# A change to a kernel

A Trainium2 kernel in Tile. Each change is traced through the code before it is run; then its result is given, and at the end why.

## The inputs

From the reference program:

~~~python
D_MODEL = 1024
BATCH = 1
SEQ = 2048
DEPTH = 2
DEC_BATCH = 8
DEC_SEQ = 1
PAST_LEN = 2048
PAGE_SIZE = 128
N_ATTN_LAYERS = (DEPTH + 1) // 2
N_DELTA_LAYERS = DEPTH // 2
MIX_W = D_MODEL
EPS = 1e-6
POOL_WINDOWS = (2, 4, 8, 16)
POOL_GROUPS = 4
POOL_W = MIX_W // 4
POOL_GC = POOL_W // POOL_GROUPS
POOL_PREFIX = max(POOL_WINDOWS) - 1
DIFF_W = MIX_W - POOL_W
DIFF_DV = 128
DIFF_HEADS = DIFF_W // DIFF_DV
DIFF_DH = DIFF_DV // 2
ROPE_THETA = 10000.0
Q_BLOCK = 128
DELTA_W = (3 * MIX_W) // 4
DELTA_DK = 128
DELTA_DV = 128
DELTA_HEADS = DELTA_W // DELTA_DV
CONV_WIDTH = 4
CONV_CH = 3 * DELTA_W
DELTA_CHUNK = 64
SG_W = MIX_W - DELTA_W
SG_GROUPS = 4
SG_GC = SG_W // SG_GROUPS
SG_CHUNK = 128
IN_E = POOL_W + 3 * DIFF_W + MIX_W
IN_O = CONV_CH + 2 * SG_W + 2 * DELTA_HEADS + MIX_W
kernel_name = 'pool_diffattn_gdn_sgmlp_hybrid_step'
~~~

The reference program's inputs, by name, type and shape:

~~~text
x_prompt: float32 [1, 2048, 1024]
x_sample: float32 [8, 1, 1024]
cache_k: float32 [1, 160, 128, 12, 64]
cache_v: float32 [1, 160, 128, 6, 128]
state_pool: float32 [1, 8, 15, 256]
state_conv: float32 [1, 8, 3, 2304]
state_delta: float32 [1, 8, 6, 128, 128]
page_table: int32 [8, 16]
norm_w: float32 [2, 1024]
w_in_e: float32 [1, 1024, 3584]
w_out_e: float32 [1, 1024, 1024]
pool_w: float32 [1, 4, 64, 64]
pool_scale: float32 [1, 256]
qn_w: float32 [1, 64]
kn_w: float32 [1, 64]
lam_qk: float32 [1, 4, 64]
subln_w: float32 [1, 128]
w_in_o: float32 [1, 1024, 3852]
w_out_o: float32 [1, 1024, 1024]
conv_w: float32 [1, 4, 2304]
a_log: float32 [1, 6]
dt_bias: float32 [1, 6]
onorm_w: float32 [1, 128]
vnorm_w: float32 [1, 4, 64]
w_s: float32 [1, 4, 128, 128]
b_s: float32 [1, 4, 128]
~~~

## The kernel

This version passes the check below. Parts that the changes do not touch are left out, as marked.

~~~python
import math
from contextlib import ExitStack, nullcontext
import numpy as np
import concourse.bass as bass
import concourse.tile as tile
from concourse import mybir
from concourse.bass import ds
from concourse.masks import make_identity
F32 = mybir.dt.float32
F32R = mybir.dt.float32r
BF16 = mybir.dt.bfloat16
I32 = mybir.dt.int32
AF = mybir.ActivationFunctionType
ALU = mybir.AluOpType
AX = mybir.AxisListType
PSUM = bass.MemoryType.PSUM
DRAM = bass.MemoryType.DRAM
P = 128
D = 1024
NT = 2048
NS = 8
NH = 6
EPS = 1e-6
NEG = -1.0e30
LAM0 = 0.8 - 0.6 * math.exp(0.0)
HALF = 1024
PAST = 2048
PAGE = 128
KT = 8
SUB = ((0, 384), (384, 384), (768, 256))
QSUB = ((0, 512), (512, 256), (768, 256))
CSUB = ((0, 342), (342, 342), (684, 340))
HW = 4 + HALF + NS
T0, T1, T2 = 4, 6, 6
VA, VB, CB = 2, 5, 14
VS, SA = "P", 2
TS = 12
PC = 1
P3 = (4, 5, 6, 7, 0, 1, 2, 3, 8, 9, 10, 11, 12, 13, 14, 15)
T5 = 4
BO, BR, BU = 2, 2, 4
DORD = (("out", 6), ("step", 5), ("merge16", 3), ("merge", 3), ("front", 1), ("blocks", 1), ("load", 0))
SP = 0
AT = dict(sc="XXDA", tr="Y", pv="B", ot="C")
W1, W2, WA, WB, WC = "P", "D", "P", "PD", "PD"
DE = "PDPPPPP"
CM = 1
BQ, QB, GB, AB = 1, 5, 1, 4
PRIO = dict(delta=1000)
OD = dict(acc="XXD", fr="C", dm="Y", rr="A", do="B", oo="B", side="C", gv0="XXD", gv1="XXD")
PB, TB = 9, 6
W0 = 4, 4, 2
WT = 0
SG, SQ, SV = 1, (1, 1, 1, 1), 3
JOBS = ("q01 q2 g0 k0 g1 p s k1 k2 g2 v0 g3 v1 g4 m v2 g5 g67".split(),
        "v01 q0 q1 g0 q2 g1 k0 g2 p s k1 g3 k2 g4 m v2 g5 g67".split())
class Net:
    def __init__(self, tc, I, O, stop=99):
        self.tc, self.nc, self.I, self.O, self.stop = tc, tc.nc, I, O, stop
        self.root = ExitStack()
        self.const = self.pool(self.root, "const", 1)
        self.sides, self.pace, self.nturn = {}, PC, 0
        self.dram = self.pool(self.root, "dram", 1, DRAM)
        self.ps, self.nbank = self.pool(self.root, "ps", 1, PSUM), {}
    def pool(self, st, name, bufs, space=None, side=None):
        kw = {} if space == DRAM else dict(reuse_waits="tile")
        if space is not None:
            kw["space"] = space
        if side is not None:
            kw["side"] = side
        return st.enter_context(self.tc.tile_pool(name=name, bufs=bufs, **kw))
    def bank(self, kind, *shape):
        tags = self.banks[kind]
        i = self.nbank.get(kind, 0)
        self.nbank[kind] = i + 1
        tag = tags[i % len(tags)]
        t = self.ps.tile([P, 512], F32, tag=tag, name=kind, bufs={"X": 2, "Y": 2}.get(tag, 1))
        n = int(np.prod(shape))
        return t[:, :n] if len(shape) == 1 else t[:, :n].rearrange(
            "p (a b) -> p a b" if len(shape) == 2 else "p (a b c) -> p a b c", **dict(zip("bc", shape[1:])))
    def constants(self):
        nc, I, c = self.nc, self.I, self.const
        self.ident = c.tile([P, P], F32, name="ident")
        make_identity(nc, self.ident)
        self.identb = c.tile([P, P], BF16, name="identb")
        make_identity(nc, self.identb)
        self.ones = c.tile([P, P], F32, name="ones")
        nc.gpsimd.memset(self.ones, 1.0)
        self.mhalf = c.tile([P, 1], F32, name="mhalf")
        nc.gpsimd.memset(self.mhalf, -0.5)
        self.eps = c.tile([P, 1], F32, name="eps")
        nc.gpsimd.memset(self.eps, EPS)
        self.ln2 = c.tile([P, 1], F32, name="ln2")
# ... lines 94 to 96 left out
    def act_set(self, i):
        nc = self.nc
        nc.scalar.add_instruction(mybir.InstLoadActFuncSet(
            name=nc.get_next_instruction_name(), act_func_set_id=i, ins=[], outs=[]))
    def rstd(self, ms, eps=EPS):
        if self.logs and eps == EPS:
            n = ms.shape[0]
            self.nc.scalar.activation(ms, ms, AF.Ln, bias=self.eps[:n])
            self.nc.scalar.activation(ms, ms, AF.Exp, scale=-0.5)
            return
        g = self.nc.gpsimd
        if eps:
            g.tensor_scalar(ms, ms, eps, None, ALU.add)
        g.tensor_tensor(ms, ms, self.mhalf[:ms.shape[0]].broadcast_to(list(ms.shape)), ALU.pow)
    def h_tile(self, src, layer, dst, n, pool, jpool, x=None, keep=None):
        nc = self.nc
        h = pool.tile([P, 4 + HALF], F32, tag="hx", name="hx")[:, :D]
        junk = h
        if x is None:
            x = h
            nc.sync.dma_start(x[:n], src)
            junk = jpool.tile([P, D], BF16, tag="hj", name="hj", bufs=1)
        ss = pool.tile([P, 1], F32, tag="hss", name="hss")
# ... lines 120 to 131 left out
    def split(self, hi, lo, src):
        self.nc.scalar.copy(hi, src)
        self.nc.vector.tensor_tensor(lo, src, hi.bitcast(F32), ALU.subtract)
    def w_unit(self, src, width):
        nc = self.nc
        n = 4 * width if width > P else 1024
        hi = self.wp.tile([P, n], F32R, tag="whi", name="whi", bufs=self.wbufs[0])
        lo = self.wp.tile([P, n], F32R, tag="wlo", name="wlo", bufs=self.wbufs[1])
        raw = self.wp.tile([P, n], F32, tag="wraw", name="wraw", bufs=self.wbufs[2])
        nc.sync.dma_start(raw, src)
        nc.scalar.copy(hi, raw)
        e = (nc.gpsimd, nc.vector)["PD".index(self.wsplit[self.turn() % len(self.wsplit)])]
        e.tensor_tensor(lo, raw, hi.bitcast(F32), ALU.subtract)
        r = lambda t: t.rearrange("p (k c) -> p k c", c=width)
        return r(hi), r(lo)
    def stream(self, srcs, ahead=2):
        q, srcs = [], list(srcs)
        def more():
            if srcs:
                q.append(self.w_unit(*srcs.pop(0)))
        for _ in range(ahead):
            more()
        def nxt():
            more()
            return q.pop(0)
        return nxt
    def mm3(self, out, ah, al, bh, bl, first, last):
        mm = self.nc.tensor.matmul
        mm(out, ah, bh, start=first, stop=False)
        mm(out, ah, bl, start=False, stop=False)
        mm(out, al, bh, start=False, stop=last)
    def tm_block(self, out, tok, units):
        for k in range(KT):
            wh, wl = units[k // 4]
            self.mm3(out, tok[0][:, k, :], tok[1][:, k, :], wh[:, k % 4, :], wl[:, k % 4, :],
                     k == 0, k == KT - 1)
    def fm_block(self, out, unit, tok):
        wh, wl = unit
        for k in range(KT):
            self.mm3(out, wh[:, k, :], wl[:, k, :], tok[0][:, k, :], tok[1][:, k, :],
                     k == 0, k == KT - 1)
    def big_pair(self, s, n):
        tag = "s" if n == 256 else "b"
        bufs = self.bigs[tag]
        w = 264 if n == 256 else n
        return [self.big.tile([P, KT, w], F32R, tag=tag + e, name=tag + e, bufs=bufs) for e in "hl"]
    def h_subs(self, half, ns, sub=QSUB):
        subs = []
        for s, (t0, n) in enumerate(sub):
            hi, lo = self.big_pair(s, n)
            m = ns if s == 2 else 0
            subs.append((hi[:, :, :n + m], lo[:, :, :n + m], half * HALF + t0, n, m))
        return subs
    def h_half(self, half, layer, src, src_s, pool, jpool, sub=SUB):
        subs = self.h_subs(half, NS if src_s is not None else 0, sub)
        for t in range(8):
            r0 = half * HALF + t * P
            self.h_tile(src[r0:r0 + P, :], layer, self.tok_tile(subs, t), P, pool, jpool)
            self.tick(self.pace)
        if src_s is not None:
            hi, lo = subs[2][:2]
            self.h_tile(src_s, layer, (hi[:, :, 256:], lo[:, :, 256:]), NS, pool, jpool)
        return subs
    def tok_tile(self, subs, t):
        for hi, lo, t0, n, ns in subs:
            o = t * P - t0 % HALF
            if 0 <= o < n:
                return hi[:, :, o:o + P], lo[:, :, o:o + P]
    def rope_tables(self):
        nc, I = self.nc, self.I
        self.qkw = self.c0.tile([P, 2, 2, 64], F32, name="qkw")
        for j, nm in enumerate(("qn_w", "kn_w")):
            w = I[nm]
            nc.sync.dma_start(self.qkw[:, j, 0, :], w.broadcast_to([P, 64]))
            for o in (0, 32):
                nc.gpsimd.tensor_copy(self.qkw[:, j, 1, o:o + 32], self.qkw[:, j, 0, 32 - o:64 - o])
        nc.gpsimd.tensor_scalar(self.qkw[:, 0], self.qkw[:, 0], 0.125, None, ALU.mult)
    def rope_half(self, pool, half, j):
        nc, I = self.nc, self.I
        t = pool.tile([P, 8, 2, 64], F32, tag="rope", name="rope", bufs=1)
        nc.sync.dma_start(t, I["rope"][half * HALF:(half + 1) * HALF].rearrange("(t p) s d -> p t s d", p=P))
        for s in range(2):
            nc.gpsimd.tensor_tensor(t[:, :, s, :], t[:, :, s, :],
                                    self.qkw[:, j, s:s + 1, :].broadcast_to([P, 8, 64]), ALU.mult)
        return t
    def qk_norm_rope(self, pool, ps, C, S, np_, nt, ng):
# ... lines 218 to 221 left out
        sq = pool.tile([P, n, 64], F32, tag="qsq", name="qsq")[:np_]
        nc.scalar.activation(sq, flat, AF.Square, scale=0.125)
        ss = pool.tile([P, n], F32, tag="qss", name="qss")[:np_]
        nc.vector.tensor_reduce(ss, sq, AX.X, ALU.add)
        a = pool.tile([P, n, 64], F32, tag="qxn", name="qxn")[:np_]
        a4 = a.rearrange("p (t g) d -> p t g d", t=nt)
        nc.vector.tensor_tensor(a4, x4, C[:, :, None, :].broadcast_to([np_, nt, ng, 64]), ALU.mult)
        b = pool.tile([P, n, 64], F32, tag="qb", name="qb")[:np_]
# ... lines 230 to 234 left out
        r = pool.tile([P, n, 64], F32, tag="qr", name="qr", bufs=3)[:np_]
# ... lines 236 to 239 left out
    def in_even(self):
        self.t5 = 5
        self.wbufs, self.wsplit = W0, WA
        self.banks = dict(acc="XXDAB", tr="Y", h="Y", side="C")
        nc, I, O = self.nc, self.I, self.O
        st = ExitStack()
# ... lines 246 to 249 left out
        nw0 = self.pool(st, "nw0", 1).tile([P, D], F32, name="nw0")
# ... lines 251 to 257 left out
        f = lambda nm, sh, dt=F32: dr.tile(sh, dt, name=nm)
# ... lines 259 to 264 left out
        W = I["w_in_e"]
        for half in range(2):
# ... lines 267 to 273 left out
            for j in JOBS[half]:
                if j[0] in "qkv":
                    kind = "qkv".index(j[0])
                    if kind < 2 and j[1] == "0":
                        rope = self.rope_half(qk, half, kind)
                        if half == 0:
                            srope = qk.tile([NS, 1, 2, 64], F32, tag="srope", name="srope")
# ... lines 281 to 306 left out
    def gate0(self, g, unit, sub, bank, pool):
        hi, lo, t0, n, ns = sub
        ps = self.bank(bank, 512)
        self.fm_block(ps[:, :n + ns], unit, (hi, lo))
        self.silu2_store(pool, ps, self.sg, g * P, t0, n, ns)
    def qkv_block(self, half, kind, cb, tp, subs, units, rope, wk):
# ... lines 313 to 320 left out
        if kind == 2:
            v = wk.tile([P, 2, 256], F32, tag="qr", name="vf", bufs=3)
# ... lines 323 to 327 left out
        if kind == 1:
            nc.sync.dma_start(rows(O["new_k_prompt"]), r)
        pt = self.bank("tr", 2, 2, P)
        for hh in range(2):
            for i in range(2):
                nc.tensor.transpose(pt[:, hh, i, :], r[:, i, hh * P:hh * P + P], self.ident)
        hi = wk.tile([P, 2, 2, P], F32R, tag="vh", name="qhi")
        lo = wk.tile([P, 2, 2, P], F32R, tag="vl", name="qlo")
# ... lines 336 to 340 left out
    def qkv_sample(self, kind, cb, sub, units, srope, wk):
# ... lines 342 to 344 left out
        if kind == 2:
            r = wk.tile([P, 1, 256], F32, tag="qr", name="sv", bufs=3)[:NS]
# ... lines 347 to 371 left out
    def pool_in(self, half, subs, nxt, wk):
        nc, I, O = self.nc, self.I, self.O
        if half == 0:
            pw = self.c0
            self.pw = pw.tile([P, 2, P], F32, name="pw")
# ... lines 377 to 380 left out
            self.psc = pw.tile([P, 2], F32, name="psc")
            nc.sync.dma_start(self.psc, I["pool_scale"][0].rearrange("(t p) -> p t", p=P), allow_slow_non_contiguous=True)
            nc.vector.tensor_scalar(self.psc, self.psc, 0.5, None, ALU.mult)
            self.icnt = pw.tile([P, 2, 16], F32, name="icnt")
            nc.sync.dma_start(self.icnt, I["icnt"])
            self.iw = pw.tile([P, 2], F32, name="iw")
            nc.sync.dma_start(self.iw, I["iw"])
            self.uhalo = pw.tile([P, 2, 16], F32, name="uhalo")
            nc.gpsimd.memset(self.uhalo, 0.0)
            self.us = pw.tile([P, 2, NS * 16], F32, name="us")
# ... lines 391 to 393 left out
        for g in range(2):
            unit = nxt()
            u = wk.tile([P, 16 + HALF], F32, tag="u", name="u", bufs=2)
# ... lines 397 to 412 left out
    def pool_sums(self, half, utiles, wk, hp):
        nc = self.nc
        for g in range(2):
            u = utiles[g]
            w1, w2 = (2, 4) if g == 0 else (8, 16)
            s = hp.tile([P, 16 + HALF], F32, tag="hx", name="us")
            L = 16 + HALF
            nc.gpsimd.tensor_tensor(s[:, 1:], u[:, 1:], u[:, :L - 1], ALU.add)
            cur, sh = s, 2
            while sh < w2:
                if sh == w1:
                    nx = hp.tile([P, 16 + HALF], F32, tag="hx", name="us")
                    nc.gpsimd.tensor_tensor(nx[64:, 2 * sh - 1:], cur[64:, 2 * sh - 1:], cur[64:, sh - 1:L - sh], ALU.add)
                    nc.gpsimd.tensor_copy(nx[:64, 16:], cur[:64, 16:])
                else:
                    nx = hp.tile([P, 16 + HALF], F32, tag="hx", name="us")
                    nc.gpsimd.tensor_tensor(nx[:, 2 * sh - 1:], cur[:, 2 * sh - 1:], cur[:, sh - 1:L - sh], ALU.add)
                cur, sh = nx, sh * 2
            if half == 0:
                d16 = wk.tile([P, 16], F32, tag="d16", name="d16")
                nc.vector.tensor_tensor(d16, cur[:, 16:32], self.icnt[:, g, :], ALU.mult)
                nc.vector.tensor_tensor(d16, d16, u[:, 16:32], ALU.subtract)
            nc.vector.scalar_tensor_tensor(u[:, 16:], cur[:, 16:], self.iw[:, g:g + 1], u[:, 16:], ALU.mult, ALU.subtract)
            if half == 0:
                nc.vector.tensor_copy(u[:, 16:32], d16)
    def pool_mix(self, half, utiles, wk):
# ... lines 439 to 441 left out
        for g in range(2):
# ... lines 443 to 449 left out
            if half == 0:
                sd = wk.tile([P, NS], F32, tag="sd", name="sd")
                for hf, w in enumerate((w1, w2)):
                    pp = slice(hf * 64, hf * 64 + 64)
                    nc.vector.tensor_reduce(sd[pp], us[pp, g, :, 16 - w:16], AX.X, ALU.add)
                nc.vector.scalar_tensor_tensor(sd, sd, self.iw[:, g:g + 1], us[:, g, :, 15], ALU.mult, ALU.subtract)
                ps = acc()
                nc.tensor.matmul(ps[:, :NS], self.pw[:, g, :], sd, start=True, stop=True)
                a = wk.tile([P, NS], F32, tag="sa", name="sa")
# ... lines 459 to 461 left out
    NJ = PAST // PAGE
    def page(self, pool, cache, b, j):
        nc = self.nc
        t = pool.tile([P, 768], F32, tag="kp", name="kp", bufs=3)
        i = b * self.NJ + j
        with self.tc.issue_after(self.mark):
            r = nc.sync.value_load(self.tab[0:1, i:i + 1], min_val=0, max_val=cache.shape[1] - 1)
        nc.sync.dma_start(t, cache[0, ds(r, 1)].rearrange("o p h d -> (o p) (h d)"))
        return t
    def store(self, dst, src):
        self.mark = self.nc.sync.dma_start(dst, src).ins
    def sample_scores(self, pool):
        nc, I, NJ = self.nc, self.I, self.NJ
        one = lambda sh, nm: pool.tile(sh, F32, name=nm, bufs=1)
        sc = one([P, NS, NJ, 12], "sc")
        for b in range(NS):
            qb = pool.tile([P, 768], F32, tag="qb", name="qb", bufs=1)
            nc.sync.dma_start(qb, self.svec[0, b:b + 1, :].broadcast_to([P, 768]))
            for j in range(NJ):
                k = self.page(pool, I["cache_k"], b, j)
                (nc.vector if j % 3 == 2 else nc.gpsimd).tensor_tensor(k, k, qb, ALU.mult)
                nc.vector.tensor_reduce(sc[:, b, j, :], k.rearrange("p (h d) -> p h d", d=64), AX.X, ALU.add)
                yield
        qn, kn = (pool.tile([P, 768], F32, tag="kp", name="qkn", bufs=3)[:NS] for _ in range(2))
# ... lines 486 to 490 left out
        sd = self.dram.tile([NS, 12], F32, name="snew")
# ... lines 492 to 494 left out
        mp = one([P, NS, 12], "mp")
        nc.vector.tensor_reduce(mp, sc.rearrange("p b j h -> p b h j"), AX.X, ALU.max)
        mpf = mp.rearrange("p b h -> p (b h)")
        pt = self.bank("side", P)
# ... lines 499 to 507 left out
        for b in range(NS):
            nc.vector.tensor_tensor(sc[:, b], sc[:, b], mp[:, b:b + 1, :].broadcast_to([P, NJ, 12]), ALU.subtract)
        nc.scalar.activation(sc, sc, AF.Exp)
        nc.vector.tensor_tensor(sn, sn, mp, ALU.subtract)
        nc.scalar.activation(sn, sn, AF.Exp)
        ls = one([P, NS, 12], "ls")
        nc.vector.tensor_reduce(ls, sc.rearrange("p b j h -> p b h j"), AX.X, ALU.add)
        pl = self.bank("side", P)
        nc.tensor.matmul(pl[:, :96], self.ones, ls.rearrange("p b h -> p (b h)"), start=True, stop=True)
        nc.vector.tensor_tensor(ls.rearrange("p b h -> p (b h)"), pl[:, :96], sn.rearrange("p b h -> p (b h)"), ALU.add)
        nc.vector.reciprocal(ls, ls)
        l2 = ls.rearrange("p b (h c) -> p b h c", c=2)
        nc.vector.tensor_scalar(l2[:, :, :, 1], l2[:, :, :, 1], self.nlam, None, ALU.mult)
        yield
        tmp = one([P, NJ, NH], "atmp")
        for b in range(NS):
            s4 = sc[:, b].rearrange("p j (h c) -> p j h c", c=2)
            cb = lambda c: l2[:, b:b + 1, :, c].broadcast_to([P, NJ, NH])
            nc.vector.tensor_tensor(self.at[:, b], s4[:, :, :, 0], cb(0), ALU.mult)
# ... lines 527 to 533 left out
        ad = self.dram.tile([NS, NH], F32, name="anew")
        nc.sync.dma_start(ad.rearrange("b h -> (b h)")[None, :], an[0:1].rearrange("p b h -> p (b h)"))
        nc.sync.dma_start(self.an8, ad)
    def sample_values(self):
        nc, I, NJ = self.nc, self.I, self.NJ
        od = self.dram.tile([NS, 768], F32, name="osamp")
        h3 = lambda a: a.rearrange("p (h d) -> p h d", d=P)
        for b in range(NS):
            acc = self.sv.tile([P, 768], F32, tag="sacc", name="sacc", bufs=1)
# ... lines 543 to 559 left out
            row = self.sv.tile([P, 768], F32, tag="kp", name="srow", bufs=3)[0:1]
# ... lines 561 to 566 left out
        o, v = (self.sv.tile([P, 768], F32, tag="kp", name="so", bufs=3)[:NS] for _ in range(2))
# ... lines 568 to 573 left out
        ss = self.sv.tile([NS, NH], F32, name="sss", bufs=1)
# ... lines 575 to 580 left out
        of = self.sv.tile([P, NH, NS], F32, name="sof", bufs=1)
        nc.vector.tensor_scalar(of, pt, self.sub_w, None, ALU.mult)
        nc.sync.dma_start(self.cat[256:, NT:].rearrange("(h p) t -> p h t", p=P), of)
    def sample_out(self, pool, hp):
        nc, I = self.nc, self.I
        x = hp.tile([P, 4 + HALF], F32, tag="hx", name="smx")[:NS, :D]
        nc.sync.dma_start(x, I["x_sample"][:, 0, :])
        cg = hp.tile([P, 4 + HALF], F32, tag="hx", name="smcg")[:, :2 * KT * NS]
# ... lines 589 to 591 left out
        hi, lo = (pool.tile([P, KT, NS], F32R, name=nm, bufs=1) for nm in ("smh", "sml"))
        nc.vector.tensor_tensor(c, c, g, ALU.mult)
        nc.vector.tensor_copy(hi, c)
        nc.vector.tensor_tensor(lo, c, hi.bitcast(F32), ALU.subtract)
        for cb in range(4):
            cs = slice(cb * 256, cb * 256 + 256)
# ... lines 598 to 605 left out
        self.nw[1] = hp.tile([P, 4 + HALF], F32, tag="hx", name="nw1")[:, :D]
        nc.sync.dma_start(self.nw[1][:NS], I["norm_w"][1:2, :].broadcast_to([NS, D]))
        self.hs = pool.tile([P, KT, NS], F32, name="hs", bufs=1)
        self.h_tile(None, 1, None, NS, hp, pool, x, self.hs)
    def tick(self, n=1, kind="delta"):
        g, p = self.sides.get(kind), PRIO.get(kind, 0)
        for _ in range(n):
            if g is None:
                break
            with self.tc.high_priority(p) if p else nullcontext():
                if next(g, 0) == 0:
                    g = self.sides[kind] = None
    def lam_const(self):
        nc, I, c = self.nc, self.I, self.const
        tmp = ExitStack()
        t = self.pool(tmp, "lam", 1)
        lq = t.tile([P, 4, 64], F32, name="lq")
        nc.sync.dma_start(lq, I["lam_qk"].rearrange("a c d -> a (c d)").broadcast_to([P, 256]))
        pr = t.tile([P, 2, 64], F32, name="lpr")
        for i in range(2):
            nc.vector.tensor_tensor(pr[:, i], lq[:, 2 * i], lq[:, 2 * i + 1], ALU.mult)
        e = c.tile([P, 2], F32, name="lexp")
        nc.vector.tensor_reduce(e, pr, AX.X, ALU.add)
        nc.scalar.activation(e, e, AF.Exp)
        self.nlam = c.tile([P, 1], F32, name="nlam")
        nc.vector.scalar_tensor_tensor(self.nlam, e[:, 1:2], -LAM0, e[:, 0:1], ALU.add, ALU.subtract)
        tmp.close()
        self.sub_w = c.tile([P, 1], F32, name="subw")
        nc.sync.dma_start(self.sub_w, I["subln_w"].rearrange("a d -> d a"), allow_slow_non_contiguous=True)
        nc.vector.tensor_scalar(self.sub_w, self.sub_w, 0.5 * (1.0 - LAM0), None, ALU.mult)
        self.at = c.tile([P, NS, self.NJ, NH], F32, name="at")
        self.an8 = c.tile([NS, NH], F32, name="an8")
        self.tab = c.tile([1, NS * self.NJ], I32, name="tab")
        nc.sync.dma_start(self.tab, I["page_table"].rearrange("b j -> (b j)")[None, :])
        self.maskb = c.tile([P, P], BF16, name="maskb")
        nc.gpsimd.memset(self.maskb, 0.0)
        nc.gpsimd.affine_select(self.maskb, self.maskb, pattern=[[-1, P]], compare_op=ALU.is_ge, fill=NEG, base=0,
                                channel_multiplier=1)
    def attention(self):
        st = ExitStack()
        nc, I = self.nc, self.I
        self.banks = AT
        kv = self.pool(st, "kv", 5)
        qp = self.pool(st, "qp", 3)
        sm = self.pool(st, "sm", 4)
        tp = self.pool(st, "tp", TB)
        pp = self.pool(st, "pp", PB)
        done = None
        for h in range(NH):
            kvt, qt = [], {}
            rev = h == NH - 1
            for j in range(4):
                cs = slice(j * 512, j * 512 + 512)
                kh = kv.tile([P, 2, 512], F32R, tag="kh", name="kh")
                kl = kv.tile([P, 2, 512], F32R, tag="kl", name="kl")
                v = kv.tile([P, 4, P], F32, tag="v", name="v")
                for s, t in ((0, kh), (1, kl)):
                    src = self.ks[h][s][:, cs].rearrange("(c d) t -> d c t", c=2)
                    for o in (0, 64):
                        nc.sync.dma_start(t[o:o + 64].bitcast(F32), src)
                j = 3 - j if rev else j
                qt[j] = q = qp.tile([P, 2, 512], F32R, tag="q", name="q")
                for s in range(2):
                    for c in range(2):
                        o = 64 * (c ^ s)
                        nc.sync.dma_start(q[o:o + 64, c, :].bitcast(F32), self.qs[h][s][64 * c:64 * c + 64, j * 512:j * 512 + 512])
                nc.sync.dma_start(v, self.vs[cs, h * P:h * P + P].rearrange("(t p) d -> p t d", p=P))
                kvt.append((kh, kl, v))
            if h == 2:
                self.sides["w_out"] = self.w_out(I["w_out_e"], [[self.wop.tile([P, KT, w], F32R, name=f"wo{c0}{e}") for e in "hl"]
                                          for c0, w in QSUB],
                           lambda: sm.tile([P, 1024], F32, tag="wr", name="wr", bufs=1), W1)
            for n, i in enumerate(reversed(range(16)) if rev else range(16)):
                self.tick(1, "w_out")
                if n % 4 == 0:
                    ss = sm.tile([P, 4], F32, tag="ss", name="ss", bufs=2)
                    ob = sm.tile([P, 4, P], F32, tag="ob", name="ob", bufs=2)
                self.attn_tile(i, kvt, qt[i // 4], ob[:, i % 4, :], ss[:, i % 4:i % 4 + 1], pp, tp, sm)
                if done:
                    self.attn_out(*done, sm)
                    done = None
                if n % 4 == 3:
                    self.rstd(ss)
                    nc.gpsimd.tensor_tensor(ob, ob, ss[:, :, None].broadcast_to([P, 4, P]), ALU.mult)
                    done = h, i // 4, ob
        self.attn_out(*done, sm)
        st.close()
    def attn_out(self, h, quad, ob, sm):
        nc = self.nc
        pt = self.bank("ot", 4, P)
        for t in range(4):
            nc.tensor.transpose(pt[:, t, :], ob[:, t, :], self.ident)
        o = sm.tile([P, 4, P], F32, tag="o", name="o", bufs=2)
        nc.scalar.mul(o, pt, self.sub_w)
        self.store(self.cat[256 + h * P:256 + h * P + P, quad * 512:quad * 512 + 512],
                   o.rearrange("p t c -> p (t c)"))
    def attn_tile(self, i, kvt, qt, o, oss, pp, tp, sm):
        nc = self.nc
        mm = nc.tensor.matmul
        nk = i + 1
        nch = (nk + 3) // 4
        q0 = (i % 4) * P
        nb = sm.tile([P, 2, 4], F32, tag="nb", name="nb")
        l = sm.tile([P, 2, 4], F32, tag="l", name="l")
        pc = []
        with self.tc.high_priority(SP) if SP else nullcontext():
            for j in range(nch):
# ... lines 713 to 715 left out
                p = pp.tile([P, 2, 512], F32, tag="p", name="p")
                for c in range(2):
                    sc = self.bank("sc", 512)
                    qc = qt[:, c, q0:q0 + P]
                    last = j == nch - 1
                    mm(sc[:, :w], qc, kh[:, c, :w], start=True, stop=False)
                    mm(sc[:, :w], qc, kl[:, c, :w], start=False, stop=not last)
                    if last:
                        mm(sc[:, n - P:n], self.identb, self.maskb, start=False, stop=True)
                    nc.vector.tensor_reduce(nb[:, c, j:j + 1], sc[:, :n], AX.X, ALU.max, negate=True)
                    nc.scalar.activation(p[:, c, :n], sc[:, :n], AF.Exp, bias=nb[:, c, j:j + 1],
                                         accum_out=l[:, c, j:j + 1])
                pc.append((p, n))
        cf = sm.tile([P, 2, 4], F32, tag="cf", name="cf")
        f = cf[:, :, :nch]
        if nch == 1:
            nc.vector.reciprocal(f, l[:, :, :1])
            nc.vector.tensor_scalar(f[:, 1, :], f[:, 1, :], self.nlam, None, ALU.mult)
        else:
            r = sm.tile([P, 2], F32, tag="r", name="r")
            m = sm.tile([P, 2], F32, tag="m", name="m")
            nc.vector.tensor_reduce(m, nb[:, :, :nch], AX.X, ALU.min)
            nc.vector.tensor_tensor(f, m[:, :, None].broadcast_to([P, 2, nch]), nb[:, :, :nch], ALU.subtract)
            nc.scalar.activation(f, f, AF.Exp)
            lf = l[:, :, :nch]
            nc.vector.tensor_tensor(lf, lf, f, ALU.mult)
            nc.vector.tensor_reduce(r, lf, AX.X, ALU.add)
            nc.vector.reciprocal(r, r)
            nc.vector.tensor_scalar(r[:, 1:2], r[:, 1:2], self.nlam, None, ALU.mult)
            nc.vector.tensor_tensor(f, f, r[:, :, None].broadcast_to([P, 2, nch]), ALU.mult)
        pv = self.bank("pv", P)
        for j in range(nch):
            p, n = pc[j]
            nc.gpsimd.tensor_tensor(p[:, 1, :n], p[:, 1, :n], cf[:, 1, j:j + 1].broadcast_to([P, n]), ALU.mult)
            turn = self.turn()
            if turn % 4 < 3:
                nc.vector.scalar_tensor_tensor(p[:, 0, :n], p[:, 0, :n], cf[:, 0, j:j + 1], p[:, 1, :n], ALU.mult, ALU.add)
            else:
                nc.gpsimd.tensor_tensor(p[:, 0, :n], p[:, 0, :n], cf[:, 0, j:j + 1].broadcast_to([P, n]), ALU.mult)
                nc.gpsimd.tensor_tensor(p[:, 0, :n], p[:, 0, :n], p[:, 1, :n], ALU.add)
            pt = self.bank("tr", 4, P)
            nt = n // P
            for t in range(nt):
                nc.tensor.transpose(pt[:, t, :], p[:, 0, t * P:t * P + P], self.ident)
            tt = tp.tile([P, 4, P], F32, tag="pt", name="pt")
            nc.scalar.copy(tt[:, :nt, :], pt[:, :nt, :])
            for t in range(nt):
                mm(pv, tt[:, t, :], kvt[j][2][:, t, :], start=j == 0 and t == 0, stop=j * 4 + t == nk - 1)
        nc.vector.tensor_copy(o, pv)
        junk = sm.tile([P, P], F32, tag="junk", name="junk", bufs=2)
        nc.scalar.activation(junk, pv, AF.Square, scale=P ** -0.5, accum_out=oss)
    def turn(self):
        self.nturn += 1
        return self.nturn
    def w_out(self, src, tiles, get, how):
        nc = self.nc
        self.wout = [(hi, lo, w) for (hi, lo), (_, w) in zip(tiles, QSUB)]
        for (hi, lo), (c0, w) in zip(tiles, QSUB):
            for k in range(0, KT, 2):
                h, l = hi[:, k:k + 2, :w], lo[:, k:k + 2, :w]
                raw = get()[:, :2 * w].rearrange("p (k c) -> p k c", c=w)
                with self.tc.issue_after(self.mark):
                    nc.sync.dma_start(raw, src[k * P:k * P + 256, c0:c0 + w].rearrange("(k p) c -> p k c", p=P))
                nc.scalar.copy(h, raw)
                e = (nc.gpsimd, nc.vector)["PD".index(how[k // 2 % len(how)])]
                e.tensor_tensor(l, raw, h.bitcast(F32), ALU.subtract)
                yield
    def out_tile(self, t0, n, cat, sg, get, x_src, dst, grps=(0, 1)):
# ... lines 784 to 793 left out
        for i, (c, g) in enumerate(cg):
            ks = slice(i * 4, i * 4 + 4)
            nc.gpsimd.tensor_tensor(c, c, g, ALU.mult)
            nc.scalar.copy(hi[:, ks], c)
            nc.vector.tensor_tensor(lo[:, ks], c, hi[:, ks].bitcast(F32), ALU.subtract)
        for i in grps:
            ps = self.bank("acc", 512)
# ... lines 801 to 809 left out
    def out_even(self):
        nc, I = self.nc, self.I
        st = ExitStack()
        self.t5 = T5
        self.banks = dict(acc="XXDA", h="Y", side="C")
        self.wp = self.pool(self.oddst, "wp", 2)
        self.wbufs = 2, 2, 1
        self.hp = hp = self.pool(self.oddst, "hp", 3)
        big = self.pool(self.oddst, "big", 1)
        self.hh, self.hl = (big.tile([P, KT, HW], F32R, name=nm) for nm in ("bh", "bl"))
# ... lines 820 to 822 left out
        self.x1 = self.dram.tile([NT + NS, D], F32, name="x1")
        self.hb = self.dram.tile([8, P, D], F32, name="hb")
        self.nw[1] = self.pool(st, "nw1", 1, side="right").tile([P, D], F32, name="nw1")
        nc.sync.dma_start(self.nw[1], I["norm_w"][1:2, :].broadcast_to([P, D]))
        get = lambda nm: (self.wp.tile([P, D], F32R, tag=nm, name=nm, bufs=2) if nm[0] == "w"
                          else wk.tile([P, D], F32, tag=nm, name=nm) if nm == "ox"
                          else wk.tile([P, 512], F32, tag=nm, name=nm, bufs=4))
        self.sides["values"] = self.sample_values()
        self.subs = self.odd_subs(0, 0)
        for n, t in enumerate(P3):
# ... lines 833 to 837 left out
            else:
                keep = hp.tile([P, 4 + HALF], F32, tag="hx", name="hk")[:, :D]
# ... lines 840 to 843 left out
    def odd_subs(self, half, ns):
        return [(*(a[:, :, 4 + t0:4 + t0 + n + (ns if t0 == 768 else 0)] for a in (self.hh, self.hl)),
                 half * HALF + t0, n, ns if t0 == 768 else 0) for t0, n in QSUB]
    def odd_consts(self, st):
        nc, I = self.nc, self.I
        c = self.pool(st, "oc", 1)
        t = lambda nm, sh, dt=F32: c.tile(sh, dt, name=nm)
# ... lines 851 to 898 left out
    def gelu2(self, pool, ps, p, w, out=None):
        nc = self.nc
        a = self.t512(pool, "ga")[:p, :w]
        out = a if out is None else out
        nc.scalar.activation(a, ps, AF.Square)
        nc.vector.tensor_scalar(a, a, 0.044715, 1.0, ALU.mult, ALU.add)
        nc.vector.tensor_tensor(a, a, ps, ALU.mult)
        nc.scalar.activation(a, a, AF.Tanh, scale=math.sqrt(2.0 / math.pi))
        nc.vector.scalar_tensor_tensor(out, a, 1.0, ps, ALU.add, ALU.mult)
        return out
    def gated_v(self, half, subs, wk, hp):
        nc = self.nc
        units = [self.nxt(), self.nxt()]
        ba = wk.tile([P, 8, 12], F32, tag="ba", name="ba")
        ss = wk.tile([P, 8, 4], F32, tag="vss", name="vss", bufs=1)
        g4 = lambda a: a.rearrange("p (t g c) -> p t g c", g=4, c=64)
        vvs = [hp.tile([P, 4 + HALF], F32, tag="hx", name="vv")[:, :D] for _ in range(2)]
        for t in range(8 + half):
# ... lines 917 to 924 left out
            s = ss[:, t, :] if t < 8 else wk.tile([NS, 4], F32, tag="vs8", name="vs8", bufs=1)
# ... lines 926 to 942 left out
    def beta_logg(self, pool, ba, p, n):
        nc = self.nc
        f = lambda nm: pool.tile([P, n, NH], F32, tag=nm, name=nm, bufs=2 if nm[0] == "b" else 1)[:p]
# ... lines 946 to 955 left out
    def odd(self):
        nc, I, O = self.nc, self.I, self.O
        st = ExitStack()
        self.banks = dict(OD, h=OD["acc"])
        self.odd_consts(st)
        wk = self.pool(st, "wk", 2)
        hp = self.hp
        dr = self.dram
        self.sg1 = dr.tile([D, NT + NS], F32, name="sg1")
        self.cat1 = dr.tile([D, NT + NS], F32, name="cat1")
        self.vd = dr.tile([NT, 256], F32, name="vd")
        self.y1 = dr.tile([2304, NT], F32, name="y1")
        W = I["w_in_o"]
# ... lines 969 to 1015 left out
        self.sides["w_out"] = self.w_out(I["w_out_o"], tiles, lambda: hp.tile([P, 4 + HALF], F32, tag="hx", name="wraw"), W2)
        def get(nm):
            if nm in ("whi", "wlo"):
                return self.wp.tile([P, D], F32R, tag=nm, name=nm, bufs=2)
            if nm[0] == "m":
                return self.t512(wk, nm)
            return hp.tile([P, 4 + HALF], F32, tag="hx", name=nm)[:, :D]
        def out(t, *grps):
            n, t0 = (P, t * P) if t < 16 else (NS, NT)
            dst = O["y_prompt"][t0:t0 + n] if t < 16 else O["y_sample"]
            self.out_tile(t0, n, self.cat1, self.sg1, get, self.x1[t0:t0 + n], dst, grps)
# ... lines 1027 to 1040 left out
    def load_half(self, hp, wk):
# ... lines 1042 to 1045 left out
        for t in range(8):
            raw = hp.tile([P, 4 + HALF], F32, tag="hx", name="hk")[:, :D]
# ... lines 1048 to 1050 left out
            nc.scalar.copy(hi, raw)
            (nc.gpsimd if t % 3 == 2 else nc.vector).tensor_tensor(lo, raw, hi.bitcast(F32), ALU.subtract)
        hi, lo = (a[:, :, 256:] for a in subs[2][:2])
        nc.vector.tensor_copy(hi, self.hs)
        nc.vector.tensor_tensor(lo, self.hs, hi.bitcast(F32), ALU.subtract)
        return subs
    def spatial(self, half, subs, wk, hp):
        nc, nxt = self.nc, self.nxt
        vvs = []
        for i in range(2):
            v = hp.tile([P, 4 + HALF], F32, tag="hx", name="vv")[:, :D].rearrange("p (t c) -> p t c", c=256)
# ... lines 1062 to 1089 left out
    def gate_block(self, wk, g, unit, sub):
        hi, lo, t0, n, ns = sub
        ps = self.bank("acc", 512)
        self.fm_block(ps[:, :n + ns], unit, (hi, lo))
        self.silu2_store(wk, ps, self.sg1, g * P, t0, n, ns)
        self.tick(self.pace)
# ... lines 1096 to 1120 left out
    def t512(self, pool, name):
        return pool.tile([P, 512], F32, tag="t512", name=name, bufs=self.t5)
    def decay(self, half, ba, wk):
        nc = self.nc
        beta, logg = self.beta_logg(wk, ba, P, 8)
        f = lambda nm: wk.tile([P, 8, NH], F32, tag=nm, name=nm)
# ... lines 1127 to 1134 left out
        nc.tensor.matmul(pl[:, :48], self.ones, lf, start=True, stop=True)
        nc.vector.tensor_tensor(kd.rearrange("p t h -> p (t h)"), pl[:, :48], G.rearrange("p t h -> p (t h)"), ALU.subtract)
        nc.scalar.activation(kd, kd, AF.Exp)
        pt = self.bank("side", P)
        nc.tensor.transpose(pt[:48, :], G.rearrange("p t h -> p (t h)"), self.ident)
        gr = wk.tile([48, P], F32, tag="gr", name="gr", bufs=1)
        nc.scalar.copy(gr, pt[:48, :])
        gd = self.dram.tile([8, NH, P], F32, name=f"grow{half}")
        nc.sync.dma_start(gd.rearrange("t h i -> (t h) i"), gr)
        return beta, nG, kd, gd
    def delta(self, half, gt, dl):
        pairs = [dict(half=half, t=t) for t in range(8)]
        items = [dict(half=half, t=t, g=g, pair=pairs[t]) for t in range(8) for g in range(2)]
        stages = dict(load=self.delta_load, front=self.delta_front, blocks=self.delta_blocks, merge16=self.delta_merge16,
                      merge=self.delta_merge, step=self.delta_step, out=self.delta_out)
        for i in range(len(items) + 6):
# ... lines 1151 to 1158 left out
    def de(self, i):
        return self.nc.vector if DE[i] == "D" else self.nc.gpsimd
    def d3(self, dl, nm, bufs, shape=(3, P)):
        return dl.tile([P, *shape], F32, tag=nm, name=nm, bufs=bufs)
# ... lines 1163 to 1175 left out
    def delta_front(self, x, gt, dl):
# ... lines 1177 to 1181 left out
        if g == 0:
            y["gs"] = []
            y["N"] = self.d3(dl, "N", 2, (6, P))
            y["ss"], y["qe"] = (dl.tile([P, 6], F32, tag=nm, name=nm, bufs=3) for nm in ("kss", "qe"))
# ... lines 1186 to 1188 left out
        A = self.d3(dl, "A", AB)
# ... lines 1190 to 1193 left out
        el = dl.tile([P, 3], F32, tag="el", name="el", bufs=5)
# ... lines 1195 to 1208 left out
        hi, lo = (dl.tile([P, 3, 2, P], F32R, tag=nm, name=nm, bufs=b) for nm, b in (("qh", 1), ("cm", CM)))
        nc.scalar.copy(hi, qk)
        self.de(6).tensor_tensor(lo, qk, hi.bitcast(F32), ALU.subtract)
        f = lambda a: a.rearrange("p a b -> p (a b)")
        for o, n in ((0, 2), (2, 1)):
# ... lines 1214 to 1221 left out
    def delta_blocks(self, y, gt, dl):
        nc = self.nc
        B = 16
        nb = P // B
        n = NH * nb
        nm = f"{y['half']}{y['t']}"
        N, ss, qe = y["N"], y["ss"], y["qe"]
        s, c = (dl.tile([P, NH], F32, tag=nm, name=nm, bufs=3) for nm in ("ks", "kc"))
# ... lines 1230 to 1236 left out
        w = lambda name, sh, bufs: dl.tile(sh, F32, tag=name, name=name, bufs=bufs)
        cp = w("ncp", [P, NH, B], 1)
        m = self.d3(dl, "cm", CM, (NH, P))
        self.de(3).tensor_tensor(m.rearrange("p h (b c) -> p h b c", c=B), N.rearrange("p h (b c) -> p h b c", c=B),
                                 self.bmask[:, None].broadcast_to([P, NH, nb, B]), ALU.mult)
        nc.vector.tensor_reduce(cp, m.rearrange("p h (b c) -> p h c b", c=B), AX.X, ALU.add)
        dn = self.dram.tile([NH, P, B], F32, name=f"dn{nm}")
# ... lines 1244 to 1251 left out
        for i in range(B - 1, 0, -1):
            r = B - i
            tv = tmp[:, :i, :r]
            nc.vector.tensor_tensor(tv, nn[:, :i, i:i + 1].broadcast_to([n, i, r]),
                                    U0[:, i:i + 1, i:].broadcast_to([n, i, r]), ALU.mult)
            nc.vector.tensor_tensor(U0[:, :i, i:], U0[:, :i, i:], tv, ALU.subtract)
        nc.vector.tensor_copy(u[:, 1], U0.rearrange("p a b -> p b a"))
        ud = self.dram.tile([2, NH, P, B], F32, name=f"ud{nm}")
# ... lines 1260 to 1263 left out
    def delta_merge16(self, y, gt, dl):
        nc = self.nc
        mm = nc.tensor.matmul
        B = 16
# ... lines 1268 to 1270 left out
        for x in y["gs"]:
            hs = slice(x["g"] * 3, x["g"] * 3 + 3)
            U, T = self.d3(dl, "U", BU), self.d3(dl, "T", 2)
# ... lines 1274 to 1285 left out
        for x in y["gs"]:
# ... lines 1287 to 1289 left out
            for o in (0, 32, 64):
                J = slice(o, o + 32)
# ... lines 1292 to 1295 left out
            for o in (0, 32, 64):
                J = slice(o, o + 32)
                nc.vector.tensor_tensor(T[J, :, J], T[J, :, J], pt[J], ALU.subtract)
            nc.vector.tensor_tensor(U, U, pu, ALU.subtract)
    def delta_merge(self, y, gt, dl):
        nc = self.nc
# ... lines 1302 to 1310 left out
        for x in y["gs"]:
# ... lines 1312 to 1317 left out
            J, L = pairs[0]
# ... lines 1319 to 1322 left out
            J, L = pairs[0]
            nc.scalar.mul(T[L, :, J], pu[L], -1.0)
        H = P // 2
# ... lines 1326 to 1336 left out
    def delta_step(self, x, gt, dl):
# ... lines 1338 to 1341 left out
        S = self.S[g]
# ... lines 1343 to 1354 left out
        r = self.d3(dl, "re", BR)
        nc.vector.tensor_tensor(r, vt, p1, ALU.subtract)
        p2 = self.bank("rr", 3, P)
        for i in range(3):
# ... lines 1359 to 1369 left out
        o, ss = self.d3(dl, "o", BO), dl.tile([P, 3], F32, tag="oss", name="oss", bufs=2)
# ... lines 1371 to 1376 left out
    def delta_out(self, x, gt, dl):
        nc = self.nc
        pt = self.bank("oo", 3, P)
        for i in range(3):
            nc.tensor.transpose(pt[:, i, :], x["o"][:, i, :], self.ident)
        o, g, c0 = self.d3(dl, "o", BO), x["g"], x["c0"]
        nc.scalar.mul(o, pt, self.onw)
        nc.sync.dma_start(self.cat1[g * 384:g * 384 + 384, c0:c0 + P].rearrange("(h p) t -> p h t", p=P), o)
    def sample_delta(self, wk, hp):
        nc, I, O = self.nc, self.I, self.O
# ... lines 1387 to 1389 left out
        arena = hp.tile([P, 4 + HALF], F32, tag="hx", name="arena")
        used = [0]
        def f(nm, sh):
            n = int(np.prod(sh[1:]))
            a = arena[:sh[0], used[0]:used[0] + n]
            used[0] += n
            return a if len(sh) == 2 else a.rearrange("p (a b) -> p a b", b=sh[2])
# ... lines 1397 to 1418 left out
        bd = self.dram.tile([2, NH, NS], F32, name="sbgd")
# ... lines 1420 to 1433 left out
        def load(b):
            s = hp.tile([P, 4 + HALF], F32, tag="hx", name="s0")[:, :768].rearrange("p (h v) -> p h v", v=P)
            nc.sync.dma_start(s, sd[0, b].rearrange("h k v -> k h v"))
            return s
# ... lines 1438 to 1446 left out
        nc.vector.tensor_tensor(dlt, po[:, :, 0], bb[:, 1, :], ALU.mult)
        nc.vector.scalar_tensor_tensor(dlt, v, 0.5, dlt, ALU.mult, ALU.subtract)
        nc.vector.tensor_tensor(dlt, dlt, bb[:, 0, :], ALU.mult)
        nc.vector.tensor_tensor(o, po[:, :, 1], bb[:, 1, :], ALU.mult)
# ... lines 1451 to 1457 left out
        dd = self.dram.tile([NH, NS, P], F32, name="sdd")
        nc.sync.dma_start(dd.rearrange("h b v -> (h b) v"), dr)
        def load2(b, g):
            s = hp.tile([P, 4 + HALF], F32, tag="hx", name="s1")[:, :768].rearrange("p (h v) -> p h v", v=P)
            nc.sync.dma_start(s[:, :3], sd[0, b, g:g + 3].rearrange("h k v -> k h v"))
            nc.sync.dma_start(s[:, 3:], dd[g:g + 3, b:b + 1, :].rearrange("h o v -> o h v").broadcast_to([P, 3, P]))
            return s[:, :3], s[:, 3:], b, g
# ... lines 1465 to 1483 left out
    def sample_sg(self, wk):
        nc, I, O = self.nc, self.I, self.O
        nc.sync.dma_start(O["new_sg_v_sample"], self.vv_s)
        w0 = wk.tile([NS, 2, 4], F32, tag="w0", name="w0", bufs=1)
        nc.sync.dma_start(w0[:, 0, :], I["w_st"][:, 0, 0:1].rearrange("g o -> o g").broadcast_to([NS, 4]), allow_slow_non_contiguous=True)
        nc.sync.dma_start(w0[:, 1, :], I["b_s"][0, :, 0:1].rearrange("g o -> o g").broadcast_to([NS, 4]), allow_slow_non_contiguous=True)
        m = wk.tile([NS, 4, 64], F32, tag="sgm", name="sgm", bufs=1)
# ... lines 1491 to 1497 left out
        d = wk.tile([P, 2, NS], F32, tag="sgd", name="sgd", bufs=1)
        nc.vector.scalar_tensor_tensor(d, pt, 0.25, self.us_s, ALU.mult, ALU.mult)
        nc.sync.dma_start(self.cat1[768:, NT:].rearrange("(g p) b -> p g b", p=P), d)
    def run(self):
        self.constants()
        self.in_even()
        wst, self.oddst, self.svst = ExitStack(), ExitStack(), ExitStack()
        self.sv = self.pool(self.svst, "sv", 1, side="right")
        self.wop = self.pool(wst, "wo", 1, side="right")
        if self.stop > 1:
            self.attention()
        if self.stop > 2:
            self.out_even()
        wst.close()
        if self.stop > 3:
            self.odd()
        self.oddst.close()
        self.root.close()
OUTS = {
# ... lines 1517 to 1524 left out
def prepare(inputs):
    A = {k: np.ascontiguousarray(v) for k, v in inputs.items()}
# ... lines 1527 to 1551 left out
    d["w_st"] = np.ascontiguousarray(A["w_s"][0].transpose(0, 2, 1))
    sc = np.pad(A["state_conv"][0], ((0, 0), (0, 1), (0, 0)))
    d["state_conv_t"] = np.ascontiguousarray(sc.transpose(2, 0, 1)).reshape(2304, NS * 4)
    j, i = np.arange(P)[:, None], np.arange(P)[None, :]
    d["lmask"] = ((j // 32 == i // 32) & (j // 16 % 2 == 0) & (i // 16 % 2 == 1)).astype(np.float32)
# ... lines 1557 to 1568 left out
_ORDER = ("y_prompt", "y_sample", "new_k_prompt", "new_v_prompt", "new_k_sample", "new_v_sample", "new_pool_prompt",
          "new_pool_sample", "new_conv_prompt", "new_conv_sample", "new_delta_prompt", "new_delta_sample",
          "new_sg_v_sample")
def kernel(**inputs):
# ... lines 1573 to 1576 left out
    I = {k: nc.dram_tensor(f"in_{k}", a.shape, mybir.dt.from_np(a.dtype), kind="ExternalInput").ap()
         for k, a in arrays.items()}
    O = {k: nc.dram_tensor(f"out_{k}", s, F32, kind="ExternalOutput").ap() for k, s in OUTS.items()}
# ... lines 1580 to 1598 left out
~~~

## The check

Each version is built for the chip and then run in the instruction-level simulator with its race detector on. The run must end, and the outputs must be finite and agree with the reference within bounds. A version can fail by a data race, a semaphore race, a deadlock, NaN or inf, wrong values, a read of memory that it has not written, or a refusal by the build. The simulator fills memory that was never written with NaN and refuses most reads of bytes that still belong to an earlier tile. Tile gives a tile its slot at its first write; tiles of one tag take their slots in the order in which the code first writes them, while other ready work may be reordered; a deadlock over slots is found when the kernel is built. The race detector takes semaphore waits and drains, with what follows from them, as order. Queue order serves between TensorE's matmuls and transposes, except in the row-tile case below; on another engine it does not order a compute instruction's write after an earlier compute instruction's read, whatever the distance. It also counts as data races, when nothing orders them, two engines on one PSUM bank and 32-partition quadrant, reads included; two matmuls from different row tiles of one tiling mode into one bank and quadrant; and two Pool instructions in which different Q7 cores both read or both write the same 16 partitions, the cores being counted from each operand's start partition. A wait on an engine's compute instruction covers its earlier compute instructions. Most reads of SBUF or PSUM bytes last written under another tensor's name are refused, padding included.

## Change 1, to the kernel above

~~~diff
--- before.py
+++ after.py
@@ -41,7 +41,7 @@
 BO, BR, BU = 2, 2, 4
 DORD = (("out", 6), ("step", 5), ("merge16", 3), ("merge", 3), ("front", 1), ("blocks", 1), ("load", 0))
 SP = 0
-AT = dict(sc="XXDA", tr="Y", pv="B", ot="C")
+AT = dict(sc="XXDAC", tr="Y", pv="B", ot="Y")
 W1, W2, WA, WB, WC = "P", "D", "P", "PD", "PD"
 DE = "PDPPPPP"
 CM = 1
@@ -630,6 +630,9 @@
         self.nlam = c.tile([P, 1], F32, name="nlam")
         nc.vector.scalar_tensor_tensor(self.nlam, e[:, 1:2], -LAM0, e[:, 0:1], ALU.add, ALU.subtract)
         tmp.close()
+        self.nl2 = c.tile([P, 2], F32, name="nl2")
+        nc.gpsimd.memset(self.nl2, 1.0)
+        nc.vector.tensor_copy(self.nl2[:, 1:2], self.nlam)
         self.sub_w = c.tile([P, 1], F32, name="subw")
         nc.sync.dma_start(self.sub_w, I["subln_w"].rearrange("a d -> d a"), allow_slow_non_contiguous=True)
         nc.vector.tensor_scalar(self.sub_w, self.sub_w, 0.5 * (1.0 - LAM0), None, ALU.mult)
@@ -735,23 +738,22 @@
             r = sm.tile([P, 2], F32, tag="r", name="r")
             m = sm.tile([P, 2], F32, tag="m", name="m")
             nc.vector.tensor_reduce(m, nb[:, :, :nch], AX.X, ALU.min)
-            nc.vector.tensor_tensor(f, m[:, :, None].broadcast_to([P, 2, nch]), nb[:, :, :nch], ALU.subtract)
+            nc.gpsimd.tensor_tensor(f, m[:, :, None].broadcast_to([P, 2, nch]), nb[:, :, :nch], ALU.subtract)
             nc.scalar.activation(f, f, AF.Exp)
             lf = l[:, :, :nch]
             nc.vector.tensor_tensor(lf, lf, f, ALU.mult)
+            nc.gpsimd.tensor_tensor(f, f, self.nl2[:, :, None].broadcast_to([P, 2, nch]), ALU.mult)
             nc.vector.tensor_reduce(r, lf, AX.X, ALU.add)
             nc.vector.reciprocal(r, r)
-            nc.vector.tensor_scalar(r[:, 1:2], r[:, 1:2], self.nlam, None, ALU.mult)
             nc.vector.tensor_tensor(f, f, r[:, :, None].broadcast_to([P, 2, nch]), ALU.mult)
         pv = self.bank("pv", P)
         for j in range(nch):
             p, n = pc[j]
-            nc.gpsimd.tensor_tensor(p[:, 1, :n], p[:, 1, :n], cf[:, 1, j:j + 1].broadcast_to([P, n]), ALU.mult)
-            turn = self.turn()
-            if turn % 4 < 3:
+            nc.gpsimd.tensor_scalar(p[:, 1, :n], p[:, 1, :n], cf[:, 1, j:j + 1], None, ALU.mult)
+            if self.turn() % 4 < 3:
                 nc.vector.scalar_tensor_tensor(p[:, 0, :n], p[:, 0, :n], cf[:, 0, j:j + 1], p[:, 1, :n], ALU.mult, ALU.add)
             else:
-                nc.gpsimd.tensor_tensor(p[:, 0, :n], p[:, 0, :n], cf[:, 0, j:j + 1].broadcast_to([P, n]), ALU.mult)
+                nc.gpsimd.tensor_scalar(p[:, 0, :n], p[:, 0, :n], cf[:, 0, j:j + 1], None, ALU.mult)
                 nc.gpsimd.tensor_tensor(p[:, 0, :n], p[:, 0, :n], p[:, 1, :n], ALU.add)
             pt = self.bank("tr", 4, P)
             nt = n // P
@@ -761,7 +763,7 @@
             nc.scalar.copy(tt[:, :nt, :], pt[:, :nt, :])
             for t in range(nt):
                 mm(pv, tt[:, t, :], kvt[j][2][:, t, :], start=j == 0 and t == 0, stop=j * 4 + t == nk - 1)
-        nc.vector.tensor_copy(o, pv)
+        nc.gpsimd.tensor_copy(o, pv)
         junk = sm.tile([P, P], F32, tag="junk", name="junk", bufs=2)
         nc.scalar.activation(junk, pv, AF.Square, scale=P ** -0.5, accum_out=oss)
     def turn(self):
~~~

### Trace

1. The diff, hunk by hunk.
 - `AT`: `sc` rotates over tags X, X, D, A, C; `ot` moves from C to Y, which `tr` also uses.
 - `lam_const`: a new const tile `nl2` [P, 2], set by a Pool memset and a DVE copy of `nlam` into column 1.
 - `attn_tile`, branch `nch > 1`: the subtraction giving `f` moves to Pool; a Pool multiply of `f` by `nl2` is added after `lf`; the DVE scaling of `r[:, 1:2]` by `nlam` goes.
 - Loop over j: two Pool `tensor_tensor` multiplies with a broadcast become Pool `tensor_scalar` with a [P, 1] pointer scalar; `turn` is inlined.
 - End: `nc.vector.tensor_copy(o, pv)` becomes `nc.gpsimd.tensor_copy(o, pv)`.

2. Banks. `bank` makes tiles of [P, 512] F32, 2048 bytes, one bank each, with two slots for X and Y and one for the others. Tags are X(2), Y(2), D, A, B, C: 2+2+1+1+1+1 = 8 banks. The change introduces no new tag, so the total stays at 8 of 8.
 In `attn_tile` the counter `nbank["sc"]` continues from earlier kinds; the index is modulo 5. Trips 0 to 4 give X, X, D, A, C, and trip 5 gives X again. Each `sc` tile is read by a DVE reduce and an ACT exp, then released; none is held across another `sc`. C therefore frees without needing a later `sc` tile.

3. Question: can `side` users of C deadlock with `sc` on C? `self.banks = AT` has no `side` key, so a `bank("side", ...)` call during attention would raise a KeyError both before and after. `attention` ticks only `w_out`, whose printed body takes no bank. The earlier C tiles of `in_even` are released by their last reader before attention's first C write. No cycle appears.

4. `ot` on Y. In `attn_out`, `pt = self.bank("ot", 4, P)` gets four transposes, then `nc.scalar.mul(o, pt, self.sub_w)`. It is called after `attn_tile` returns, when each `tr` tile of that call has its transposes and its `nc.scalar.copy(tt..., pt...)` already in the code. With two slots on Y, the sequence tr, tr, ot, tr frees slot by slot in code order; the reader of each is an ACT instruction that depends only on that tile's transposes and a slot of `tt`. `tt` slots (TB = 6) free after the `pv` matmuls of earlier j. For tile i = 15, nch = 4, so four `tr` tiles pass through two slots, each copied out before the third needs a slot. The shape [P, 4, 128] is 512 words, the whole bank. The suspicion of a cycle closes.

5. `nl2`. The Pool memset writes both columns, and the DVE copy then overwrites column 1 from `nlam`. Both write one tile, so Tile's WAW tracking adds a wait. `nlam` is written by `scalar_tensor_tensor` on DVE before it. The const tile stays live, because `self.const` belongs to `self.root`; `tmp.close()` releases only the `lam` pool. Its data is 8 bytes per partition, small growth. The call site of `lam_const` lies in left-out lines, but `self.nlam` is already required from the same function.

6. Values in the `nch > 1` branch. `m` is the min of negated maxima, `f = m - nb`, then Exp. Before: lf = l·f, r = 1/sum(lf), r[1]·nlam, f·r. After: lf = l·f uses the unscaled f, because the Pool multiply comes after it in code and must wait on the DVE read (WAR, tracked). Then f[:,1,:] becomes f·nlam and f·r gives f·nlam/sum. Column 0 is multiplied by 1.0. The product is the same up to rounding.
 For i = 4, nch = 2: `f` is [128, 2, 2] and `self.nl2[:, :, None].broadcast_to([P, 2, 2])` has the same form as the `m` broadcast. For i = 15, nch = 4, the shape is [128, 2, 4]. For i = 0 to 3, nch = 1, and the other branch still scales `f[:, 1, :]` by `nlam`, without `nl2`.

7. Pool operands there: `m`, `nb`, `f`, `nl2` are all SBUF tiles, F32. Cross-engine order on `f`: Pool subtract, ACT Exp, DVE lf, Pool multiply, DVE multiply by r; each step shares the tile `cf`, so Tile emits the waits. Pool instructions here span partitions 0 to 127 from start 0, so core k always handles its own 16 partitions; no pair of different cores meets.

8. Pool `tensor_scalar`: operands `p[:, 1, :n]`, with scalar `cf[:, 1, j:j + 1]`, a [P, 1] F32 SBUF operand. The passing code uses `g.tensor_scalar(ms, ms, eps, None, ALU.add)` on Pool with an immediate only; the Trainium skill does not settle pointer scalars on Pool specifically. The arithmetic is equal to the broadcast multiply. This point carries a little uncertainty and no printed contradiction. `self.turn()` is called once per j, as before.

9. The last hunk: `nc.gpsimd.tensor_copy(o, pv)`. The source is `pv = self.bank("pv", P)`, made by `self.ps.tile(...)`, where `self.ps` is `self.pool(self.root, "ps", 1, PSUM)`. So `pv` is PSUM, tag B, [128, 128] F32. The destination `o` is `ob[:, i % 4, :]` in SBUF.
 The Trainium skill, on its PSUM page, states that GpSimd has no PSUM read or write port and that any GpSimd operation with a PSUM operand fails the back end's verifier. The statement names `nc.gpsimd` explicitly, so Tile's engine choice, which applies to `nc.any`, does not reroute it. It is traced for each of the 16 tiles of 6 heads: first at h = 0, i = 0, then every later tile. No branch skips it.

10. Check of the rest of that instruction: `junk` Square on ACT also reads `pv`, and would be ordered against a copy only by tile dependencies between Pool and ACT reads; that order would matter only if the copy could exist at all. It is met before any run.

11. Weighing. Banks, slot order, `nl2` and the moved lambda factor close. The Pool read of a PSUM tile is unconditional and illegal for that engine on every schedule, and it is found while the kernel is being built, ahead of any simulated value or race. The forecast is a refusal by the build because of `nc.gpsimd.tensor_copy(o, pv)`.

Verdict before the run: the build refuses it (chance of passing: 2 in 100).

### Result

The version was refused by the build.

~~~text
ValueError: I-10345 (InstTensorCopy): ins[0], tensor 'pv_10337', is in PSUM, which the Pool engine (nc.gpsimd) cannot read or write, and the compiler refuses it. Issue this instruction on nc.vector or nc.scalar, or give it a tensor in SBUF
  line 1583, in kernel: Net(tc, I, O).run()
  line 1510, in run: self.attention()
  line 686, in attention: self.attn_tile(i, kvt, qt[i // 4], ob[:, i % 4, :], ss[:, i % 4:i % 4 + 1], pp, tp, sm)
  line 766, in attn_tile: nc.gpsimd.tensor_copy(o, pv)
~~~

## Trying a fix

Step 9 found this fault: `pv_10337` in the message is the tile of `self.bank("pv", P)`, and I-10345 is `nc.gpsimd.tensor_copy(o, pv)` at line 766. The copy needs an engine that reads PSUM; `nc.vector` had it before. No other printed Pool line of the change takes PSUM.

~~~diff
--- before.py
+++ after.py
@@ -764,5 +764,5 @@
             for t in range(nt):
                 mm(pv, tt[:, t, :], kvt[j][2][:, t, :], start=j == 0 and t == 0, stop=j * 4 + t == nk - 1)
-        nc.gpsimd.tensor_copy(o, pv)
+        nc.vector.tensor_copy(o, pv)
         junk = sm.tile([P, P], F32, tag="junk", name="junk", bufs=2)
         nc.scalar.activation(junk, pv, AF.Square, scale=P ** -0.5, accum_out=oss)
~~~

VectorE can read PSUM, and the passing kernel had this same copy, with Tile keeping it apart from the ScalarE `Square` on the same bank. The other moves to Pool stay. Risks that the refusal may have hidden are the `nl2` tile in a possibly full SBUF, the [P, 1] scalars of the Pool `tensor_scalar` lines, and `ot` sharing Y with `tr`. The trace closes the slot order, so a pass is likely. Chance of passing: 87 in 100.

The patched version passed the check.

The pass confirms that this copy was the one fault the check met; the patched version was not run on a chip. The patch cures the fault for the check and adds no order beyond what the first kernel had. It gives up one part of the change, the move of this copy off VectorE; by the message the copy could also go to `nc.scalar`, which was not run. The other hunks passed together, none tested alone.

## Why change 1 failed

A Pool instruction may take no PSUM operand. The Trainium skill's PSUM page gives the rule: GpSimd has no PSUM port, and such an operand fails the verifier. Before the change the copy out of `pv` was on `nc.vector`, which may read PSUM, and the printed Pool lines of `attn_tile` worked on tiles from the `sm` and `pp` pools, both SBUF.

On a chip. The build refuses this version, so no program exists and nothing reaches a chip.

The trace in hindsight. The forecast was right, by the true cause. Step 9 decided it, following `pv` through `bank` to the `PSUM` pool and finding the Pool copy unconditional.

Two steps have false words. Step 2 says the counter "continues from earlier kinds"; `self.nbank.get(kind, 0)` keeps one counter per kind. Its rotation X, X, D, A, C is correct. Step 4 says that the reader of each Y tile needs only that tile's transposes and a slot of `tt`; the reader of `ot`, `nc.scalar.mul(o, pt, self.sub_w)`, writes a tile of tag `o` instead and also reads `self.sub_w`. Its conclusion holds, since the patched version was built with `ot` on Y.

The patched version keeps the other edits, so its pass settles for this check the doubt of step 8 on a Pool `tensor_scalar` with a [P, 1] scalar. The `sc` and `ot` banks of steps 2 to 4 and the moved lambda factor of step 6 passed with it.

To carry over. When a change puts an instruction on `nc.gpsimd`, trace each operand to the pool that made its tile; a tile from a PSUM pool is refused as a Pool operand.
